# A change to a kernel

A Trainium2 kernel in Tile for eight cores. Each change is traced through the code before it is run; then its result is given, and at the end why.

## The inputs

From the reference program:

~~~python
D_MODEL = 2048
BATCH = 1
SEQ = 256
DEPTH = 2
S5_WIDTH = D_MODEL // 2
S5_GROUP = 16
S5_GROUPS = S5_WIDTH // S5_GROUP
S5_STATE = 64
RET_WIDTH = D_MODEL // 2
RET_HEADS = 4
RET_HEAD_DIM = RET_WIDTH // RET_HEADS
RET_CHUNK = 128
RET_ROPE_THETA = 10000.0
EVEN_IN_WIDTH = S5_WIDTH + 4 * RET_WIDTH
ATT_HEADS = 16
ATT_KV_HEADS = 4
ATT_HEAD_DIM = D_MODEL // ATT_HEADS
ATT_GROUP = ATT_HEADS // ATT_KV_HEADS
ATT_WINDOW = 128
ATT_BLOCK = 128
ROPE_THETA = 500000.0
ROPE_DIM = ATT_HEAD_DIM // 4
ODD_IN_WIDTH = (ATT_HEADS + 2 * ATT_KV_HEADS) * ATT_HEAD_DIM
D_FF = 4 * D_MODEL
N_EVEN = (DEPTH + 1) // 2
N_ODD = DEPTH // 2
DEEPNORM_ALPHA = (2 * DEPTH) ** 0.25
DEEPNORM_BETA = (8 * DEPTH) ** -0.25
LN_EPS = 1e-5
HEAD_NORM_EPS = 1e-6
NEG_INF = -1e30
kernel_name = 'hybrid_s5_retention_swa_encoder'
F32 = jnp.float32
~~~

## The kernel

This version passes the check below. Parts that the changes do not touch are left out, as marked.

~~~python
import math
from contextlib import ExitStack, contextmanager
import numpy as np
import ml_dtypes
import concourse.bass as bass
from concourse import mybir
from concourse.libnrt import PhysicalAddress, get_dma_mask_from_physical, logical_to_physical_core_id
F32 = mybir.dt.float32
BF = mybir.dt.bfloat16
ALU = mybir.AluOpType
ACT = mybir.ActivationFunctionType
AX = mybir.AxisListType
G8 = [list(range(8))]
ALL = ("core_a", "core_b", "hbm")
ALPHA = 4 ** 0.25
TWO_PI = 2 * math.pi
SAFE = 1 - 2e-7
MAGIC = 1.5 * 2 ** 23
def input_shard_spec():
    return {
        "mlp_w1": (None, None, ALL),
        "mlp_w2": (None, ALL, None),
        "s5_lambda_re": (None, None, ALL, None),
        "s5_lambda_im": (None, None, ALL, None),
        "s5_log_step": (None, None, ALL),
        "s5_b_re": (None, None, ALL, None, None),
        "s5_b_im": (None, None, ALL, None, None),
        "s5_c_re": (None, None, ALL, None, None),
        "s5_c_im": (None, None, ALL, None, None),
        "s5_d": (None, ALL, None),
        "s5_w_glu": (None, None, ALL),
        "s5_b_glu": (None, ALL),
        "ret_log_decay": (None, None, ("core_a", "core_b")),
        "odd_w_out": (None, ALL, None),
        "attn_sink": (None, ALL),
    }
def _consts():
    p = np.arange(128)
    cols = {}
    cols["J"] = (p[:, None] // 8 == p[None, :] // 8).astype(np.float32) / 2048.0
    kt = np.zeros((128, 72))
    r = np.arange(4)
# ... lines 43 to 48 left out
    fa = 1.0 / (500000.0 ** (np.arange(16, dtype=np.float32) / np.float32(16)))
    anga = fa.astype(np.float32)[:, None] * np.arange(256, dtype=np.float32)[None, :]
    arope = np.zeros((32, 512))
    arope[0:16, 0:256] = arope[16:32, 0:256] = np.cos(anga.astype(np.float64))
    arope[0:16, 256:] = -np.sin(anga.astype(np.float64))
    arope[16:32, 256:] = np.sin(anga.astype(np.float64))
    def pack(d, dt):
        o, f = 0, {}
        for k, v in d.items():
            f[k] = (o, o + v.shape[1])
            o += v.shape[1]
        return np.ascontiguousarray(np.concatenate(list(d.values()), axis=1).astype(dt)), f
# ... lines 61 to 76 left out
    fr = 1.0 / (10000.0 ** (np.arange(128, dtype=np.float32) / np.float32(128)))
    ang = fr.astype(np.float32)[:, None] * np.arange(256, dtype=np.float32)[None, :]
    rr = np.stack([np.cos(ang.astype(np.float64)), np.sin(ang.astype(np.float64))], axis=1)
    rr = np.ascontiguousarray(rr.astype(ml_dtypes.bfloat16))
    return arr, f, brr, b, rr, np.ascontiguousarray(arope.astype(np.float32))
def kernel(tc, ins, outs):
    nc = tc.nc
    with ExitStack() as st:
        st.enter_context(tc.manual_schedule())
        _body(tc, ins, outs, st)
def _body(tc, ins, outs, st):
    nc = tc.nc
    V, S, P, T, SY = nc.vector, nc.scalar, nc.gpsimd, nc.tensor, nc.sync
# ... lines 90 to 95 left out
    def tt(eng, o, a, b, op):
        return eng.tensor_tensor(out=o, in0=a, in1=b, op=op)
    cp = st.enter_context(tc.sbuf_pool(name="const", bufs=1))
    wp = st.enter_context(tc.sbuf_pool(name="weights", bufs=1))
    mp = st.enter_context(tc.sbuf_pool(name="comm", bufs=1))
    sp = st.enter_context(tc.sbuf_pool(name="small", bufs=2))
    pbig = st.enter_context(tc.psum_pool(name="pbig", bufs=1))
    pmm = st.enter_context(tc.psum_pool(name="pmm", bufs=2))
    pax = st.enter_context(tc.psum_pool(name="pax", bufs=2))
    x_in = ins["x"]
    cF = cp.tile([128, carr.shape[1]], F32, name="cF")
    cB = cp.tile([128, cbrr.shape[1]], BF, name="cB")
    rope = cp.tile([32, 512], F32, name="rope")
    def CF(k):
        return cF[:, cf[k][0]:cf[k][1]]
    def CB(k):
        return cB[:, cb[k][0]:cb[k][1]]
    ident = CB("I")
    wA = wp.tile([128, 16, 1024], BF, name="wA", tag="wA")
    wB0 = wp.tile([128, 16, 512], BF, name="wB0", tag="wB0")
    scr = wp.tile([128, 2, 2048], BF, name="scr", tag="wB1")
    xown = cp.tile([128, 2, 256], BF, name="xown")
    gb = cp.tile([128, 2, 4, 256], BF, name="gb")
    gam, bet = gb[:, 0], gb[:, 1]
    ngam = cp.tile([128, 4, 256], BF, name="ngam")
    sink = cp.tile([128, 2], BF, name="sink")
    eps5 = cp.tile([128, 1], F32, name="eps5")
    mhalf = cp.tile([128, 2], F32, name="mhalf")
    halfpi = cp.tile([128, 1], F32, name="halfpi")
    nlog16 = cp.tile([128, 1], F32, name="nlog16")
    warm = cp.tile([128, 1], F32, name="warm")
    xcur = [cp.tile([128, 256], F32, name=f"xcur{b}") for b in range(2)]
    a2s = [[mp.tile([128, 1024], BF, name=f"a2s{b}{h}") for h in range(2)] for b in range(2)]
    a2r = [[mp.tile([128, 1024], BF, name=f"a2r{b}{h}") for h in range(2)] for b in range(2)]
    ags = [mp.tile([128, 256], BF, name=f"ags{b}") for b in range(2)]
    agr = [[[mp.tile([128, 8, 128], BF, name=f"agr{g}{b}{h}") for h in range(2)] for b in range(2)] for g in range(1)]
    yall = mp.tile([128, 8, 256], BF, name="yall")
    yall2 = [yall]
    hT = [mp.tile([128, 8, 128], BF, name=f"hT{b}") for b in range(2)]
    def kview(b, kt):
        c, h = kt // 2, kt % 2
        return agr[cur["g"]][b][h][:, :, c * 16:c * 16 + 16]
    KORD = [2 * c + h for h in range(2) for c in range(8)]
    def bigs():
        return [pbig.tile([128, 512], F32, name=f"big{n}", tag=f"big{n}") for n in range(4)]
    def evac_bank(b, n, ps):
        o = a2s[b][n // 2][:, (n % 2) * 512:(n % 2) * 512 + 512]
        if n % 2:
            S.copy(out=o, in_=ps[:])
        else:
            V.tensor_copy(out=o, in_=ps[:])
    cur = {"g": 0}
    PIECES = [(0, slice(0, 1024)), (1, slice(0, 1024))]
    FINE = [(0, slice(0, 1024)), (1, slice(0, 512)), (1, slice(512, 1024))]
    @contextmanager
    def stage(a2a=(PIECES, PIECES), ag=(), split=False, fewer=0):
        outs_ = [a2r[b][h][:, cs] for b, p in enumerate(a2a) for h, cs in p] + list(ag)
        n = len(outs_) - (0 if split else len(a2a[0]) - 1) - fewer
        with tc.collective(replica_groups=G8, shared_outs=outs_, sems=n, stream="st") as cc:
            cur["cc"], cur["sems"] = cc, list(cc.sems)
            yield
    def cast(pairs, kind, pat):
        cc, sem = cur["cc"], cur["sems"].pop(0)
        inc = 0
        for o, i in pairs:
            inc += cc.remote_dma_broadcast_einops(o, i, remote_sem=sem, **{kind: pat})
        cc.wait_inc(sem, inc, acquire=[o for o, _ in pairs])
    def send(b, pieces=PIECES, split=False):
        pr = [(a2r[b][h][:, cs], a2s[b][h][:, cs]) for h, cs in pieces]
        for g in ([pr] if b == 0 and not split else [[x] for x in pr]):
            cast(g, "rearrange", "R (S t) f -> S (R t) f")
    def pair_send(cc, sem, dst, src):
        for arm in tc.SwitchCoreId([mybir.EngineType.Pool], n=256):
            here = int(arm) % 128
            there = logical_to_physical_core_id(arm.logical ^ 1, arm.node_id_4)
            pa = PhysicalAddress.from_phys(there)
            mask = get_dma_mask_from_physical(here, there)
            assert mask == 0xFFFF and pa.rid == arm.pa.rid
            cc.remote_dma(dst, src, remote_sem=sem, pid=pa.pnc, routing_id=pa.rid, dma_engine_mask=mask)
    def warm_pe(n, src=None, big=None):
        w = (pbig if big else pmm).tile([128, 512], F32, name="w", tag=big or "mm")
        r = yall[:, 0:2, :].rearrange("p a x -> p (a x)") if src is None else src
        for _ in range(n):
            T.matmul(out=w[:], lhsT=r[:, 0:128], rhs=r, start=True, stop=True)
    def warm_sqrt():
        S.activation(out=warm[:], in_=eps5[:], func=ACT.Abs_reciprocal_sqrt)
    lnst = [{}, {}]
    def ln_p(b, cs):
        L = lnst[b]
        if 0 in cs:
            L["pr"] = (pbig if b else pax).tile([128, 256], F32, name="pr", tag="big1" if b else "aux")
        pr = L["pr"]
        es0 = cb["Es"][0]
        for c in cs:
            T.matmul(out=pr[:], lhsT=cB[:, es0 + 7 - c:es0 + 135 - c],
                     rhs=a2r[b][c // 4][:, (c % 4) * 256:(c % 4) * 256 + 256], start=(c == 0), stop=(c == 7))
    def ln_a(b, li, done=0):
        L = lnst[b]
        ln_p(b, range(done, 8))
        pr = L["pr"]
        z = sp.tile([128, 256], F32, name="z")
        xprev = xown[:, b, :] if li == 0 else xcur[b][:]
        s12 = sp.tile([128, 2], F32, name="s12")
        V.scalar_tensor_tensor(out=z[:], in0=xprev, scalar=ALPHA, in1=pr[:], op0=ALU.mult, op1=ALU.add,
                               accum_out=s12[:, 0:1])
        junk = sp.tile([128, 256], F32, name="junk")
        S.activation(out=junk[:], in_=z[:], func=ACT.Square, accum_out=s12[:, 1:2])
        zg = sp.tile([128, 256], F32, name="zg")
        tt(V, zg[:], z[:], gam[:, li, :], ALU.mult)
        L["s12"], L["zg"] = s12, zg
    def ln_b(b, li, final=False):
        L = lnst[b]
        pst = pax.tile([128, 2], F32, name="pst", tag="aux")
        T.matmul(out=pst[:, 0:2], lhsT=CF("J"), rhs=L["s12"][:], start=True, stop=True)
        var = sp.tile([128, 1], F32, name="var")
        V.tensor_scalar(out=var[:], in0=pst[:, 0:1], scalar1=pst[:, 0:1], scalar2=pst[:, 1:2], op0=ALU.mult, op1=ALU.subtract)
        rstd = sp.tile([128, 1], F32, name="rstd")
        S.activation(out=rstd[:], in_=var[:], func=ACT.Abs_reciprocal_sqrt, bias=eps5[:], scale=-1.0)
        if final:
            tz = sp.tile([128, 256], F32, name="tz")
            V.scalar_tensor_tensor(out=tz[:], in0=ngam[:, li, :], scalar=pst[:, 0:1], in1=L["zg"][:], op0=ALU.mult, op1=ALU.add)
            V.scalar_tensor_tensor(out=ags[b][:], in0=tz[:], scalar=rstd[:], in1=bet[:, li, :], op0=ALU.mult, op1=ALU.add)
            return
        mean = sp.tile([128, 1], F32, name="mean")
        tzb = sp.tile([128, 256], BF, name="tzb")
        V.scalar_tensor_tensor(out=tzb[:], in0=ngam[:, li, :], scalar=pst[:, 0:1], in1=L["zg"][:], op0=ALU.mult, op1=ALU.add)
        dr = sp.tile([128, 128], BF, name="dr")
        V.tensor_scalar_mul(out=dr[:], in0=ident, scalar1=rstd[:])
        V.tensor_copy(out=mean[:], in_=pst[:, 0:1])
        L["tzb"], L["dr"], L["rstd"], L["mean"] = tzb, dr, rstd, mean
    def ln_c(b, li):
        L = lnst[b]
        for h in range(2):
            cs = slice(h * 128, (h + 1) * 128)
            pt = pax.tile([128, 128], F32, name="pt", tag="aux")
            T.matmul(out=pt[:], lhsT=bet[:, li, cs], rhs=ident, start=True, stop=False)
            T.matmul(out=pt[:], lhsT=L["tzb"][:, cs], rhs=L["dr"][:], start=False, stop=True)
            o = ags[b][:, cs].rearrange("p (c t) -> p c t", c=8)
            i = pt[:].rearrange("p (t c) -> p c t", c=8)
            if h == 0:
                V.tensor_copy(out=o, in_=i)
            else:
                S.copy(out=o, in_=i)
    def ln_x(b, li):
        L = lnst[b]
        V.scalar_tensor_tensor(out=L["zg"][:], in0=ngam[:, li, :], scalar=L["mean"][:], in1=L["zg"][:], op0=ALU.mult, op1=ALU.add)
        V.scalar_tensor_tensor(out=xcur[b][:], in0=L["zg"][:], scalar=L["rstd"][:], in1=bet[:, li, :],
                               op0=ALU.mult, op1=ALU.add)
    def gather(b):
        for h in range(2):
            cast([(agr[cur["g"]][b][h][:], ags[b][:, h * 128:(h + 1) * 128])], "repeat", "R p f -> S p R f")
    AGR = [[agr[0][b][h][:] for b in range(2) for h in range(2)]]
    parts = [[slice(0, 64), slice(64, 128)], [slice(32 * i, 32 * i + 32) for i in range(4)]]
    A2A, REP = dict(rearrange="R (S t) f -> S (R t) f"), dict(repeat="R p f -> S p R f")
    def issue(pairs, how, sem):
        return sum(cur["cc"].remote_dma_broadcast_einops(o, i, remote_sem=sem, **how) for o, i in pairs)
    def store(b):
        ov = out[0, b * 128:(b + 1) * 128, :].rearrange("(r t) (c f) -> (t c) r f", r=8, c=8)
        for n, ps in enumerate(parts[b]):
            (S if b and n % 2 else SY).dma_start(out=ov[ps], in_=yall2[b][ps])
    def mlp1(w1t, hooks):
        for half in range(2):
            for b in range(2):
                ph = pmm.tile([128, 4, 128], F32, name="ph", tag="mm")
                for h in range(2):
                    for i in range(4):
                        for kt in range(h, 16, 2):
                            T.matmul(out=ph[:, i, :], lhsT=w1t[half][:, kt, i * 128:(i + 1) * 128], rhs=kview(b, kt),
                                     start=(i == 0 and kt == 0), stop=(i == 3 and kt == 15))
                        f = hooks.pop((half, b, h, i), None)
                        if f is not None:
                            f()
                rl = sp.tile([128, 4, 128], F32, name="rl")
                S.activation(out=rl[:], in_=ph[:], func=ACT.Relu)
                tt(V, hT[b][:, half * 4:half * 4 + 4, :], rl[:], rl[:], ALU.mult)
    def col_block(b, n, lhs, rhs):
        ps = pbig.tile([128, 512], F32, name=f"big{n}", tag=f"big{n}")
        for k, (l, r) in enumerate(zip(lhs, rhs)):
            T.matmul(out=ps[:], lhsT=l, rhs=r[:, n * 512:(n + 1) * 512], start=(k == 0), stop=(k == len(lhs) - 1))
        evac_bank(b, n, ps)
    def mlp2(b, n, w2t):
        col_block(b, n, [hT[b][:, k, :] for k in range(8)], [w2t[k // 4][:, k % 4, :] for k in range(8)])
    w1in = ins["mlp_w1"].rearrange("l (kt p) c -> l p kt c", p=128)
    w2in = ins["mlp_w2"].rearrange("l (kt p) c -> l p kt c", p=128)
    def w1_piece(wt, l, c0, q, after, k0=0, k1=16):
        V.tensor_copy(out=wt[0:1, k0, c0:c0 + 1], in_=after)
        SY.dma_start(out=wt[:, k0:k1, c0:c0 + 256], in_=w1in[l, :, k0:k1, 256 * q:256 * q + 256])
    with tc.sbuf_pool(name="ph0", bufs=1) as p0:
        wo0 = p0.tile([128, 2, 2048], BF, name="wo0")
        wglu = p0.tile([128, 8, 128], BF, name="wglu")
        xT = p0.tile([128, 16, 256], BF, name="xT")
        rcs = p0.tile([128, 2, 256], BF, name="rcs")
        lamc = p0.tile([24, 2, 64], BF, name="lamc")
        bb = p0.tile([128, 2, 8, 16], BF, name="bb")
        cnat = p0.tile([128, 2, 2, 64], BF, name="cnat")
        rld = p0.tile([128, 2], BF, name="rld")
        dsb = p0.tile([48, 128], BF, name="dsb")
        bgl = p0.tile([128, 1], BF, name="bgl")
        bz = p0.tile([128, 2, 8, 48], BF, name="bz")
        Eg = p0.tile([128, 4, 132], BF, name="Eg")
        kd2 = p0.tile([48, 8, 16, 7], BF, name="kd2")
        Eg2 = p0.tile([128, 4, 224], BF, name="Eg2")
        Hs = p0.tile([128, 8, 2, 64], BF, name="Hs")
        dd = p0.tile([128, 2, 256], F32, name="dd")
        def pt_(shape, dt, name, **kw):
            return p0.tile(shape, dt, name=name, **kw)
        P.iota(dd[:], pattern=[[-128, 2], [1, 256]], base=0, channel_multiplier=-1,
               allow_small_or_imprecise_dtypes=True)
        spid = SY.partition_id()
        k0 = cf["kt"][0]
        first = SY.snap((spid % 2) * 8, min_val=0, max_val=8)
        korder = [first, SY.snap(8 - first, min_val=0, max_val=8)]
        S.dma_start(out=cB[:, 0:128], in_=c16[:, 0:128])
        S.dma_start(out=rld[:], in_=ins["ret_log_decay"][0, :, 0].unsqueeze(0).broadcast_to([128, 2]))
        S.dma_start(out=lamc[16:24, :, :], in_=ins["s5_log_step"][0].rearrange("d g -> g d").unsqueeze(2).broadcast_to([8, 2, 64]))
        for i, k in enumerate(("s5_lambda_re", "s5_lambda_im")):
            S.dma_start(out=lamc[8 * i:8 * i + 8, :, :], in_=ins[k][0].rearrange("d g p -> g d p"))
        for b in range(2):
            for h in range(2):
                SY.dma_start(out=a2s[b][h][:], in_=x_in[0, b * 128:(b + 1) * 128, bass.ds(korder[h] * 128, 1024)])
        V.memset(eps5[:], 1e-5)
        S.activation(out=warm[:], in_=eps5[:], func=ACT.Exp)
        P.dma_start(out=cF[:, k0:], in_=c32[:, k0:])
        for i, k in enumerate(("s5_b_re", "s5_b_im")):
            for d in range(2):
                (SY if i and d else P).dma_start(out=bb[64 * d:64 * d + 64, i, :, :], in_=ins[k][0, d].rearrange("g p c -> p g c"))
        for i, k in enumerate(("s5_c_re", "s5_c_im")):
            P.dma_start(out=cnat[:, i, :, :], in_=ins[k][0].rearrange("d g c p -> (g c) d p"))
# ... lines 324 to 338 left out
        SY.dma_start(out=wo0[:, 1, :], in_=wo_in[bass.ds(spid * 128 + 1024, 128), :])
        for i, k in enumerate(("ln_g", "ln_b")):
            for t in range(4):
                SY.dma_start(out=gb[8 * t:8 * t + 8, i, :, :], in_=ins[k].rearrange("l i (c f) -> c (l i) f", c=8))
        half_s = [a2s[0][0][:], a2s[0][1][:, 0:512]]
        half_r = [agr[0][0][0][:].rearrange("p a x -> p (a x)"), agr[0][0][1][:, 0:4, :].rearrange("p a x -> p (a x)")]
        blk = ExitStack()
        cc0 = blk.enter_context(tc.collective(replica_groups=G8, shared_outs=[yall[:]] + half_r, sems=3, stream="g00"))
        vpid = V.partition_id()
        own = vpid % 2
# ... lines 349 to 356 left out
        V.tensor_scalar_max(out=dec[:], in0=dd[:], scalar1=0.0)
        V.tensor_scalar_min(out=dec2[:], in0=dd[:], scalar1=0.0)
        V.scalar_tensor_tensor(out=gl[:], in0=rld[:], scalar=-1.0, in1=rld[:], op0=ALU.mult, op1=ALU.max)
        V.tensor_scalar_mul(out=gln[:], in0=gl[:, 0:1], scalar1=-1.0)
# ... lines 361 to 366 left out
        S.activation(out=dec[:], in_=dec[:], func=ACT.Exp, scale=gln[:], bias=nlog16[:])
        S.activation(out=dec2[:], in_=dec2[:], func=ACT.Exp, scale=gl[:, 1:2])
        pl = pax.tile([128, 24], BF, name="pl", tag="aux")
        T.transpose(out=pl[:], in_=lamc[:].rearrange("g d p -> g (d p)"), identity=cB[0:24, 0:24])
        ptx = []
        for b in range(2):
            for hf in range(2):
                pt = pbig.tile([128, 8, 128], BF, name="ptx", tag=f"big{2 * b + hf}")
                for i in range(8):
                    T.transpose(out=pt[:, i, :], in_=a2s[b][hf][:, i * 128:(i + 1) * 128], identity=ident)
                ptx.append((pt, xT[:, hf * 8:hf * 8 + 8, b * 128:(b + 1) * 128]))
        warm_pe(6, zsrc)
        lam = pt_([128, 16], F32, "lam")
        V.tensor_copy(out=lam[:], in_=pl[:, 0:16])
        stp = pt_([128, 8], F32, "stp")
        S.activation(out=stp[:], in_=pl[:, 16:24], func=ACT.Exp)
        S.copy(out=ptx[0][1], in_=ptx[0][0][:])
        lim = lam[:, 8:16]
        lre = pt_([128, 8], F32, "lre")
        den = pt_([128, 8], F32, "den")
        u1 = pt_([128, 8], F32, "u1")
        V.tensor_scalar_min(out=lre[:], in0=lam[:, 0:8], scalar1=-1e-4)
# ... lines 389 to 391 left out
        V.scalar_tensor_tensor(out=tu[:], in0=lim, scalar=1.0 / TWO_PI, in1=stp[:], op0=ALU.mult, op1=ALU.mult)
# ... lines 393 to 395 left out
        V.tensor_scalar(out=tur[:], in0=tu[:], scalar1=MAGIC, scalar2=-MAGIC, op0=ALU.add, op1=ALU.add)
# ... lines 397 to 404 left out
        S.activation(out=mg[:], in_=mg[:], func=ACT.Exp)
        S.activation(out=m4_[:], in_=al[:], func=ACT.Exp, scale=4.0)
        S.activation(out=ta[:], in_=al[:], func=ACT.Tanh, scale=0.5)
# ... lines 408 to 414 left out
        V.reciprocal(out=den[:], in_=den[:])
        V.tensor_scalar(out=rA[:], in0=aA[:], scalar1=MAGIC, scalar2=-MAGIC, op0=ALU.add, op1=ALU.add)
# ... lines 417 to 420 left out
        V.scalar_tensor_tensor(out=rA[:], in0=aA[:], scalar=-1.0, in1=aA[:], op0=ALU.mult, op1=ALU.max)
        tt(V, lid[:], lim, den[:], ALU.mult)
        S.activation(out=csA[:, 1], in_=aA[:], func=ACT.Sin, scale=TWO_PI * SAFE)
        S.activation(out=csA[:, 0], in_=rA[:], func=ACT.Sin, scale=-TWO_PI * SAFE, bias=halfpi[:])
        s1 = pt_([128, 8], F32, "s1")
        s2 = pt_([128, 8], F32, "s2")
        S.activation(out=s2[:], in_=tu[:], func=ACT.Sin, scale=math.pi)
        S.activation(out=s1[:], in_=tu[:], func=ACT.Sin, scale=TWO_PI * SAFE)
        S.copy(out=ptx[3][1], in_=ptx[3][0][:])
        em = pt_([128, 8], F32, "em")
        V.tensor_scalar(out=em[:], in0=ta[:], scalar1=-1.0, scalar2=1.0, op0=ALU.mult, op1=ALU.add)
        V.reciprocal(out=em[:], in_=em[:])
        V.scalar_tensor_tensor(out=em[:], in0=em[:], scalar=2.0, in1=ta[:], op0=ALU.mult, op1=ALU.mult)
# ... lines 434 to 436 left out
        BE = scr[:, 0, 0:1024].rearrange("p (i g c j) -> p i g c j", i=2, g=8, c=16)
        CE = scr[:, 0, 1024:2048].rearrange("p (i g c j) -> p i g c j", i=2, g=8, c=16)
# ... lines 439 to 453 left out
        def bc(a):
            return a.unsqueeze(2).broadcast_to(w4)
        tq = [a2r[i // 2][i % 2][:, 0:512].rearrange("p (g c j) -> p g c j", g=8, c=16) for i in range(4)]
        tt(V, tq[1], bc(pwi[:, 1]), BE[:, 1], ALU.mult)
        tt(V, tq[3], bc(pwi[:, 1]), BE[:, 0], ALU.mult)
# ... lines 459 to 492 left out
        W = pt_([128, 2, 8, 80], BF, "W")
        pu = pbig.tile([128, 256], F32, name="pu", tag="big0")
        for kt in range(16):
            T.matmul(out=pu[:], lhsT=wA[:, kt, 0:128], rhs=xT[:, kt, :], start=(kt == 0), stop=(kt == 15))
        uj = pt_([128, 4, 64], BF, "uj")
        S.copy(out=uj[:], in_=pu[:].rearrange("p (n j) -> p j n", j=4))
        pw1 = [pax.tile([128, 4, 128], BF, name="pw1", tag="aux") for i in range(2)]
        for i in range(2):
            for a in range(4):
                T.transpose(out=pw1[i][:, a, :], in_=W1[:, i, 2 * a:2 * a + 2].rearrange("p g c j -> p (g c j)"), identity=ident)
        pcn = pax.tile([128, 2, 128], BF, name="pcn", tag="aux")
        for i in range(2):
            T.transpose(out=pcn[:, i, :], in_=cnat[:, i, :, :].rearrange("q d p -> q (d p)"), identity=ident)
        pU = pbig.tile([128, 4, 64], F32, name="pU", tag="big1")
# ... lines 507 to 510 left out
        U = pt_([128, 4, 64], BF, "U")
        Ur = pt_([128, 4, 64], BF, "Ur")
        S.copy(out=W1T[:, 0], in_=pw1[0][:])
        cc_ = pt_([128, 2, 8, 16], BF, "cc_")
        S.copy(out=cc_[:].rearrange("p i g c -> p (i g c)"), in_=pcn[:].rearrange("p i x -> p (i x)"))
        for i in range(2):
            P.tensor_copy(out=CE[:, i], in_=cc_[:, i].unsqueeze(3).broadcast_to(w4))
# ... lines 518 to 520 left out
        V.tensor_scalar(out=rB[:], in0=aB[:], scalar1=MAGIC, scalar2=-MAGIC, op0=ALU.add, op1=ALU.add)
        tt(V, aB[:], aB[:], rB[:], ALU.subtract)
        V.tensor_copy(out=W1T[:, 1], in_=pw1[1][:])
        S.copy(out=U[:], in_=pU[:])
        V.tensor_copy(out=Ur[:], in_=U[:, :, ::-1])
        S.activation(out=rB[:], in_=aB[:], func=ACT.Abs)
        S.activation(out=csB[:, 1], in_=aB[:], func=ACT.Sin, scale=TWO_PI * SAFE)
# ... lines 528 to 543 left out
        V.scalar_tensor_tensor(out=pz[:, 1].rearrange(fl), in0=v3[:].rearrange(fl), scalar=-1.0, in1=v4[:].rearrange(fl),
                               op0=ALU.mult, op1=ALU.subtract)
# ... lines 546 to 549 left out
        def lag0(i, fa, fb):
            y1 = pt_(x3, F32, f"y1{i}")
            y2 = pt_(x3, F32, f"y2{i}")
            tt(P, y1[:], cc_[:, 0], fa[:].unsqueeze(2).broadcast_to(x3), ALU.mult)
            tt(P, y2[:], cc_[:, 1], fb[:].unsqueeze(2).broadcast_to(x3), ALU.mult)
            tt(P, W[:, i, :, 64:80], y1[:], y2[:], ALU.add)
# ... lines 556 to 560 left out
        def qk_proj(w0, d):
            if d == 0:
                pq.append(pmm.tile([128, 2, 256], F32, name="pq", tag="mm"))
            for kt in range(8):
                T.matmul(out=pq[-1][:, d, :], lhsT=wA[:, kt, w0 + 128 * d:w0 + 128 * d + 128], rhs=xT[:, kt, :],
                         start=(d == 0 and kt == 0), stop=False, skip_group_check=True)
        rcb = rcs[:, 0, :].unsqueeze(1).broadcast_to([128, 2, 256])
        rsb = rcs[:, 1, :].unsqueeze(1).broadcast_to([128, 2, 256])
# ... lines 569 to 572 left out
        def rot(i):
            tt(V, e1[:], qb[i][:], rcb, ALU.mult)
            tt(V, e2[:], qb[i][:], rsb, ALU.mult)
            tt(V, qkr[i][:, 0], e1[:, 0], e2[:, 1], ALU.subtract)
            tt(V, qkr[i][:, 1], e1[:, 1], e2[:, 0], ALU.add)
        pS = [pbig.tile([128, 4, 2, 64], F32, name=f"pS{h}", tag=f"big{2 + h}") for h in range(2)]
        Sb = [pt_([128, 4, 2, 64], BF, f"Sb{h}") for h in range(2)]
        for h in range(2):
            hs = slice(64 * h, 64 * h + 64)
            for a in range(4):
                for i in range(2):
                    T.matmul(out=pS[h][0:64, a, i, :], lhsT=W1T[hs, i, a, 0:64], rhs=U[hs, a, :], start=True, stop=True)
                    T.matmul(out=pS[h][64:128, a, i, :], lhsT=W1T[hs, i, a, 64:128], rhs=Ur[hs, a, :], start=True, stop=True)
            S.copy(out=Sb[h][:], in_=pS[h][:])
            if h == 0:
                S.activation(out=csB[:, 0], in_=rB[:], func=ACT.Sin, scale=-TWO_PI * SAFE, bias=halfpi[:])
        m4 = [128, 4, 2, 64]
        def mod(h, hook=None):
            fl = "p g a n -> p (g a n)"
            cosb = csB[:, 0, h::2].unsqueeze(2).broadcast_to(m4)
# ... lines 593 to 601 left out
            V.tensor_tensor_scan(out=hh[:].rearrange(fl), data0=data0[:, h].rearrange(fl), data1=gg[:].rearrange(fl),
                                 initial=0.0, op0=ALU.mult, op1=ALU.add)
            if hook is not None:
                hook()
            mC = pt_(m4, BF, f"mC{h}")
# ... lines 607 to 615 left out
        def states(h, mC, mD, eng, los):
            for lo, hi in ((l, l + 64) for l in los):
                dst = slice(1, 64) if lo == 0 else slice(62, None, -1)
                tt(eng, Hs[lo:hi, h::2, 0, dst], mC[lo:hi, :, 0, 0:63], mD[lo:hi, :, 1, 0:63], ALU.subtract)
                tt(eng, Hs[lo:hi, h::2, 1, dst], mC[lo:hi, :, 1, 0:63], mD[lo:hi, :, 0, 0:63], ALU.add)
        def taps(q):
            pk = pax.tile([48, 4, 80], F32, name="pk", tag="aux")
            for g in range(4):
                for i in range(2):
                    T.matmul(out=pk[:, g], lhsT=bz[:, i, 4 * q + g, :], rhs=W[:, i, 4 * q + g], start=(i == 0), stop=(i == 1))
            pkv = pk[:, :, 0:64].rearrange("p g (c s) -> p g c s", c=16)
            gs = slice(4 * q, 4 * q + 4)
            S.copy(out=kd2[0:16, gs, :, 3], in_=pk[0:16, :, 64:80])
            S.copy(out=kd2[0:16, gs, :, 4:7], in_=pkv[0:16, :, :, 0:3])
            S.copy(out=kd2[32:48, gs, :, 0:3], in_=pkv[32:48, :, :, 1:4])
            return lambda: tt(V, kd2[32:48, gs, :, 3], pk[32:48, :, 64:80], dI[32:48, gs], ALU.add)
        pv = []
        def v_proj():
            pv.append(pbig.tile([128, 2, 256], F32, name="pv", tag="big0"))
            for b in range(2):
                for kt in range(8):
                    T.matmul(out=pv[0][:, b, :], lhsT=xT[:, kt, b * 128:(b + 1) * 128], rhs=wA[:, kt, 640:896],
                             start=(b == 0 and kt == 0), stop=False, skip_group_check=True)
        def half(i, p):
            o = half_s[0][:, 512 * i:512 * i + 512] if i < 2 else half_s[1]
            S.copy(out=o, in_=p[:].rearrange("p a x -> p (a x)"))
# ... lines 642 to 656 left out
        S.activation(out=warm[:], in_=eps5[:], func=ACT.Gelu_apprx_tanh)
# ... lines 658 to 664 left out
        mod(1, lambda: [f() for f in adds])
        cc0.wait_inc(cc0.sems[0], 16, acquire=[half_r[0]])
        cc0.wait_inc(cc0.sems[1], 16, acquire=[half_r[1]])
        pgt_ = pbig.tile([128, 2, 128], F32, name="pgt", tag="big1")
        pgt = [pgt_[:, b] for b in range(2)]
        def add_half(p, r, o):
            f = "p a x -> p (a x)"
            T.matmul(out=p[:].rearrange(f), lhsT=ident, rhs=r, start=False, stop=True, skip_group_check=True)
            S.copy(out=o[:], in_=p[:])
        def g_proj(b):
            for kt in range(16):
                T.matmul(out=pgt[b], lhsT=xT[:, kt, b * 128:(b + 1) * 128], rhs=wA[:, kt, 896:1024],
                         start=(kt == 0), stop=(kt == 15))
# ... lines 678 to 681 left out
        ptp = pbig.tile([128, 256], F32, name="ptp", tag="big3")
        e30 = cb["E3"][0]
        for h in range(2):
            for jr in range(4):
                o0 = e30 + 132 * h + 3 - jr
                T.matmul(out=ptp[:], lhsT=cB[0:48, o0:o0 + 128], rhs=kd2[:, h::2, :, jr:jr + 4],
                         start=(h == 0 and jr == 0), stop=(h == 1 and jr == 3))
        pY = pbig.tile([128, 4, 64], F32, name="pY", tag="big2")
        for a in range(4):
            for i in range(2):
                T.matmul(out=pY[0:64, a, :], lhsT=W[:, i, 2 * a, 0:64], rhs=Hs[:, 2 * a, i, :],
                         start=(a == 0 and i == 0), stop=False)
        toep = pt_([128, 4, 64], BF, "toep")
        S.copy(out=toep[:].rearrange("p g x -> p (g x)"), in_=ptp[:])
        rot(0)
        rot(1)
        for a in range(4):
            T.matmul(out=pY[0:64, a, :], lhsT=toep[0:64, a, :], rhs=U[0:64, a, :], start=False, stop=(a == 3))
        for a in range(4):
            for i in range(2):
                T.matmul(out=pY[64:128, a, :], lhsT=W[:, i, 2 * a + 1, 0:64], rhs=Hs[:, 2 * a + 1, i, :],
                         start=(a == 0 and i == 0), stop=False)
        for a in range(4):
            T.matmul(out=pY[64:128, a, :], lhsT=toep[64:128, a, :], rhs=U[64:128, a, :], start=False, stop=(a == 3))
        Y = pt_([128, 4, 64], BF, "Y")
        S.copy(out=Y[:], in_=pY[:])
        pY2 = pbig.tile([128, 4, 64], F32, name="pY2", tag="big3")
        for j in range(4):
# ... lines 710 to 713 left out
        S.activation(out=yT[:].rearrange("p (n j) -> p j n", j=4), in_=pY2[:], func=ACT.Gelu_apprx_tanh)
        vv = pt_([128, 2, 256], BF, "vv")
        add_half(pv[0], half_r[1], vv)
        inc = cc0.remote_dma_broadcast_einops(yall[:], yT[:], remote_sem=cc0.sems[2], repeat="R p f -> S p R f")
        cc0.wait_inc(cc0.sems[2], inc, acquire=[yall[:]])
        blk.close()
        st0 = ExitStack()
        st0.enter_context(stage(ag=AGR[0], split=True))
        def next_stage(**kw):
            st0.close()
            st0.enter_context(stage(**kw))
        V.tensor_copy(out=wB0[0:1, 0, 256:257], in_=yT[0:1, 0:1])
# ... lines 726 to 731 left out
        V.tensor_scalar_mul(out=hb[:], in0=bgl[:], scalar1=0.5)
        yh = pt_([128, 256], BF, "yh")
        V.tensor_scalar_mul(out=yh[:], in0=yT[:], scalar1=0.5)
        pp = [pt_([128, 256], BF, f"pp{j}") for j in range(2)]
        for jb in range(2):
            psc = (pmm if jb == 0 else pax).tile([128, 256], F32, name="psc", tag="mm" if jb == 0 else "aux")
# ... lines 738 to 744 left out
        def gate(b):
            S.activation(out=tg[b][:], in_=pgt[b], func=ACT.Tanh, scale=0.5)
        def gate_v(b):
            V.scalar_tensor_tensor(out=sg[b][:], in0=tg[b][:], scalar=1.0, in1=pgt[b], op0=ALU.add, op1=ALU.mult)
# ... lines 749 to 752 left out
        for b in range(2):
            po.append((pmm if b == 0 else pax).tile([128, 256], F32, name="po", tag="mm" if b == 0 else "aux"))
# ... lines 755 to 761 left out
        V.tensor_scalar_add(out=rt[:], in0=mv[:, :, 1], scalar1=1e-6)
        tt(P, rt[:], rt[:], mhalf[:], ALU.pow)
        gate(1)
        pgl = pbig.tile([128, 256], F32, name="pgl", tag="big2")
# ... lines 766 to 768 left out
        S.activation(out=sgm[:], in_=pgl[:], func=ACT.Tanh, bias=hb[:], scale=0.5)
# ... lines 770 to 780 left out
        V.scalar_tensor_tensor(out=s5o[:], in0=sgm[:], scalar=1.0, in1=yh[:], op0=ALU.add, op1=ALU.mult)
        warm_pe(1, zsrc)
        wB1 = wp.tile([128, 16, 512], BF, name="wB1", tag="wB1")
        ptr = pax.tile([128, 2, 128], BF, name="ptr", tag="aux")
# ... lines 785 to 787 left out
        V.tensor_copy(out=reto[:], in_=ptr[:].rearrange("p b x -> p (b x)"))
        for b in range(2):
            for n in range(4):
                if (b, n) == (1, 2):
                    w1_piece(wB1, 0, 0, 2, a2s[1][0][0:1, 1023:1024], 0, 8)
                if (b, n) == (1, 3):
                    ln_p(0, range(4))
                    ln_a(0, 0, 4)
                col_block(b, n, [t[:, b * 128:(b + 1) * 128] for t in (s5o, reto)], [wo0[:, 0, :], wo0[:, 1, :]])
            send(b, split=True)
            ls = slice(0, 1) if b == 0 else slice(1, 4)
            P.tensor_scalar(out=ngam[:, ls], in0=gam[:, ls], scalar1=-1.0, scalar2=0.0, op0=ALU.mult, op1=ALU.add)
    with tc.sbuf_pool(name="ph1", bufs=1, reuse_waits="tile") as p1:
        agr.append([[p1.tile([128, 8, 128], BF, name=f"agr1{b}{h}") for h in range(2)] for b in range(2)])
        AGR.append([agr[1][b][h][:] for b in range(2) for h in range(2)])
        yall2.append(p1.tile([128, 8, 256], BF, name="yall2"))
        w2a = wp.tile([128, 8, 2048], BF, name="w2a", tag="wA")
        woi = p1.tile([128, 16, 512], BF, name="woi")
        woo = p1.tile([128, 2, 2048], BF, name="woo")
        w1b = p1.tile([128, 16, 1024], BF, name="w1b")
        oin = ins["odd_w_in"][0].rearrange("(kt p) c -> p kt c", p=128)
        kv = (spid // 2) * 128
        def overlap_ln(li, w, early, mid, end, follow):
            early()
            warm_pe(w)
            ln_b(0, li)
            ln_p(1, range(4))
            warm_pe(2)
            ln_c(0, li)
            gather(0)
            mid()
            ln_a(1, li, 4)
            def second():
                ln_c(1, li)
                gather(1)
                next_stage(**follow)
                for b in range(2):
                    ln_x(b, li)
                end()
            return {(0, 0, 0, 1): lambda: ln_b(1, li), (0, 0, 0, 3): second}
        sent = [ags[b][0:1, 255:256] for b in range(2)]
        def loads_end():
            w1_piece(wB1, 0, 256, 3, sent[1])
            V.memset(w2a[0:1, 0, 0:1], 0.0)
            for n in range(4):
                SY.dma_start(out=w2a[:, :, 512 * n:512 * n + 512], in_=w2in[0, :, :, 512 * n:512 * n + 512])
            SY.dma_start(out=woi[:, :, 0:256], in_=oin[:, :, bass.ds(spid * 256, 256)])
            SY.dma_start(out=woi[:, :, 256:384], in_=oin[:, :, bass.ds(kv + 2048, 128)])
        hook = overlap_ln(0, 2, lambda: None,
                          lambda: w1_piece(wB1, 0, 0, 2, sent[0], 8, 16), loads_end, dict(a2a=(PIECES, FINE), ag=AGR[1]))
        attm = p1.tile([128, 2, 256], BF, name="attm")
        P.memset(attm[:], 0.0)
        P.affine_select(out=attm[:, 0, :], in_=attm[:, 0, :], pattern=[[-1, 256]], compare_op=ALU.is_ge,
                        fill=-1e30, base=128, channel_multiplier=1)
        P.affine_select(out=attm[:, 1, :], in_=attm[:, 1, :], pattern=[[1, 256]], compare_op=ALU.is_ge,
                        fill=-1e30, base=0, channel_multiplier=-1)
        w2t = (w2a[:, 0:4, :], w2a[:, 4:8, :])
        mlp1((wB0, wB1), hook)
        cur["g"] = 1
        w2b = [wp.tile([128, 4, 2048], BF, name=f"w2b{i}", tag=f"wB{i}") for i in range(2)]
        for n in range(4):
            mlp2(0, n, w2t)
        send(0)
        V.tensor_copy(out=woi[0:1, 0, 384:385], in_=a2s[0][1][0:1, 1023:1024])
        SY.dma_start(out=woi[:, :, 384:512], in_=oin[:, :, bass.ds(kv + 2560, 128)])
        mlp2(1, 0, w2t)
        mlp2(1, 1, w2t)
        ln_a(0, 1)
        mlp2(1, 2, w2t)
        ln_b(0, 1)
        mlp2(1, 3, w2t)
        send(1, FINE)
        ln_c(0, 1)
        gather(0)
        warm_pe(3)
        qkT = p1.tile([128, 4, 256], BF, name="qkT")
        vt = p1.tile([128, 2, 128], BF, name="vt")
        tm2 = p1.tile([32, 3, 128], F32, name="tm2")
        hdsc = 128 ** -0.5
        snk = p1.tile([128, 2], F32, name="snk")
        V.tensor_copy(out=snk[:], in_=sink[:])
        qsc = {}
        def proj(b, i, ps, part=slice(0, 16)):
            for kt in KORD[part]:
                T.matmul(out=ps, lhsT=woi[:, kt, i * 128:(i + 1) * 128], rhs=kview(b, kt),
                         start=(kt == 0), stop=(kt == 15))
        A8, B8 = slice(0, 8), slice(8, 16)
        def rotary_a(b, lo, ps, eng=None):
            n = ps.shape[1]
            bs_ = slice(b * 128, (b + 1) * 128)
            if eng is V:
                V.tensor_copy(out=qkT[:, lo:lo + n, bs_], in_=ps)
            else:
                S.copy(out=qkT[:, lo:lo + n, bs_], in_=ps)
            rt_ = p1.tile([32, n, 128], F32, name=f"rt{b}{lo}")
            ac = rope[:, b * 128:(b + 1) * 128].unsqueeze(1).broadcast_to([32, n, 128])
            tt(V, rt_[:], ps[0:32], ac, ALU.mult)
            return rt_
        def rotary_p(b, lo, n):
            bs_ = slice(b * 128, (b + 1) * 128)
            ppm = pax.tile([32, n, 128], F32, name="ppm", tag="aux")
            T.matmul(out=ppm[:], lhsT=cB[0:32, cb["P"][0]:cb["P"][1]], rhs=qkT[0:32, lo:lo + n, bs_], start=True, stop=True)
            return ppm
        def rotary_b(b, lo, rt_, ppm):
            n = ppm.shape[1]
            bs_ = slice(b * 128, (b + 1) * 128)
            as_ = rope[:, 256 + b * 128:256 + (b + 1) * 128].unsqueeze(1).broadcast_to([32, n, 128])
            tt(V, tm2[:, 0:n], ppm[:], as_, ALU.mult)
            tt(V, qkT[0:32, lo:lo + n, bs_], rt_[:], tm2[:, 0:n], ALU.add)
        def values(b):
            pv_ = pbig.tile([128, 128], F32, name="pv_", tag=f"big{1 + 2 * b}")
            proj(b, 3, pv_[:])
            vT = p1.tile([128, 128], BF, name=f"vT{b}")
            S.copy(out=vT[:], in_=pv_[:])
            return vT
        def values_t(b, vT):
            ptv = pax.tile([128, 128], BF, name="ptv", tag="aux")
            T.transpose(out=ptv[:], in_=vT[:], identity=ident)
            S.copy(out=vt[:, b, :], in_=ptv[:])
        def scores(b):
            psA = (pmm if b else pbig).tile([128, 2, 256], F32, name="psA", tag="mm" if b else "big0")
            for h in range(2):
                T.matmul(out=psA[:, h, :], lhsT=ident, rhs=attm[:, b, :], start=True, stop=False)
                T.matmul(out=psA[:, h, :], lhsT=qkT[:, h, b * 128:(b + 1) * 128], rhs=qkT[:, 2, :], start=False, stop=True)
            att[b]["ps"] = psA
        def smax(b):
            psA = att[b]["ps"]
            mx = p1.tile([128, 2], F32, name=f"mx{b}")
            V.tensor_reduce(out=mx[:], in_=psA[:], axis=AX.X, op=ALU.max)
            att[b]["mx"] = mx
        def sexp(b):
            psA, mx = att[b]["ps"], att[b]["mx"]
            nmx = p1.tile([128, 2], F32, name=f"nmx{b}")
            V.scalar_tensor_tensor(out=nmx[:], in0=mx[:], scalar=-hdsc, in1=nsnk[:], op0=ALU.mult, op1=ALU.min)
            sums = p1.tile([128, 2], F32, name=f"sums{b}")
            es = p1.tile([128, 2], F32, name=f"es{b}")
            pe = p1.tile([128, 2, 256], BF, name=f"pe{b}")
# ... lines 925 to 931 left out
        nsnk = p1.tile([128, 2], F32, name="nsnk")
        V.tensor_scalar_mul(out=nsnk[:], in0=sink[:], scalar1=-1.0)
        oT = p1.tile([128, 2, 256], BF, name="oT")
        att = [{}, {}]
        ln_a(1, 1)
        warm_pe(3)
        ln_b(1, 1)
        pqa = pmm.tile([128, 3, 128], F32, name="pqa", tag="mm")
        proj(0, 0, pqa[:, 0, :])
        ln_c(1, 1)
        gather(1)
        next_stage(ag=AGR[0])
        ln_x(0, 1)
        ln_x(1, 1)
        V.tensor_copy(out=woo[0:1, 0, 0:1], in_=agr[1][1][1][0:1, 0, 0:1])
# ... lines 947 to 949 left out
        S.activation(out=warm[:], in_=eps5[:], func=ACT.Exp)
        for i in (1, 2):
            proj(0, i, pqa[:, i, :])
        def normalise(b):
            sums, es = att[b]["sums"], att[b]["es"]
            tt(V, sums[:], sums[:], es[:], ALU.add)
            V.reciprocal(out=sums[:], in_=sums[:])
            dg = p1.tile([128, 2, 128], BF, name=f"dg{b}")
            for h in range(2):
                V.tensor_scalar_mul(out=dg[:, h, :], in0=ident, scalar1=sums[:, h:h + 1])
            att[b]["dg"] = dg
        def turn(b):
            pe, dg = att[b]["pe"], att[b]["dg"]
            pT = p1.tile([128, 2, 2, 128], BF, name=f"pT{b}")
            for h in range(2):
                ptp = pax.tile([128, 2, 128], F32, name="ptp", tag="aux")
                for kb in range(2):
                    T.matmul(out=ptp[:, kb, :], lhsT=pe[:, h, kb * 128:(kb + 1) * 128], rhs=dg[:, h, :], start=True, stop=True)
                S.copy(out=pT[:, h], in_=ptp[:])
            att[b]["pT"] = pT
        def heads(b):
            pT = att[b]["pT"]
            poT = pmm.tile([128, 2, 128], F32, name="poT", tag="mm")
            for h in range(2):
                for kb in range(2):
                    T.matmul(out=poT[:, h, :], lhsT=vt[:, kb, :], rhs=pT[:, h, kb, :], start=(kb == 0), stop=(kb == 1))
            V.tensor_copy(out=oT[:, :, b * 128:(b + 1) * 128], in_=poT[:])
        def wout(b, n0, n1):
            for n in range(n0, n1):
                col_block(b, n, [oT[:, h, b * 128:(b + 1) * 128] for h in range(2)], [woo[:, h, :] for h in range(2)])
        r0 = rotary_a(0, 0, pqa[:])
        pkb = pbig.tile([128, 1, 128], F32, name="pkb", tag="big3")
# ... lines 982 to 988 left out
        pqb = pmm.tile([128, 2, 128], F32, name="pqb", tag="mm")
# ... lines 990 to 1003 left out
        scores(1)
        smax(1)
        heads(0)
        warm_pe(3, big="big3")
        sexp(1)
        wout(0, 0, 2)
        normalise(1)
        wout(0, 2, 4)
        send(0)
        turn(1)
        warm_sqrt()
        warm_pe(2, yall[:, 0:2, :].rearrange("p a x -> p (a x)"))
        heads(1)
        wout(1, 0, 2)
        cur["g"] = 0
        ln_a(0, 2)
        wout(1, 2, 4)
        send(1)
        def loads_w2b():
            w1_piece(w1b, 1, 768, 3, sent[1])
            for i in range(2):
                V.memset(w2b[i][0:1, 0, 0:1], 0.0)
            for n in range(4):
                for i in range(2):
                    SY.dma_start(out=w2b[i][:, :, 512 * n:512 * n + 512], in_=w2in[1, :, 4 * i:4 * i + 4, 512 * n:512 * n + 512])
        hook = overlap_ln(2, 3, lambda: None,
                          lambda: w1_piece(w1b, 1, 512, 2, sent[0]), loads_w2b,
                          dict(a2a=(PIECES, FINE), ag=[yall2[b][ps] for b in range(2) for ps in parts[b]], fewer=2))
        w1t = (w1b[:, :, 0:512], w1b[:, :, 512:1024])
        mlp1(w1t, hook)
        for n in range(4):
            mlp2(0, n, w2b)
        send(0)
        mlp2(1, 0, w2b)
        mlp2(1, 1, w2b)
        ln_a(0, 3)
        mlp2(1, 2, w2b)
        ln_b(0, 3, True)
        for h in range(2):
            ps = (pbig if h == 0 else pmm).tile([128, 256], F32, name="last", tag="big3" if h == 0 else "mm")
            for k in range(8):
                c0 = 1536 + 256 * h
                T.matmul(out=ps[:], lhsT=hT[1][:, k, :], rhs=w2b[k // 4][:, k % 4, c0:c0 + 256], start=(k == 0), stop=(k == 7))
            S.copy(out=a2s[1][1][:, 512 + 256 * h:768 + 256 * h], in_=ps[:])
        cc, sems = cur["cc"], cur["sems"]
        pairs = [(a2r[1][h][:, cs], a2s[1][h][:, cs]) for h, cs in FINE]
        y0 = [(yall2[0][ps], ags[0][ps]) for ps in parts[0]]
        n0 = issue(pairs[:2], A2A, sems[0])
        cc.wait_inc(sems[0], n0, acquire=[o for o, _ in pairs[:2]])
        n2 = issue(y0[:1], REP, sems[2])
        n1 = issue(pairs[2:], A2A, sems[1])
        cc.wait_inc(sems[1], n1, acquire=[pairs[2][0]])
        n2 += issue(y0[1:], REP, sems[2])
        cc.wait_inc(sems[2], n2, acquire=[o for o, _ in y0])
        store(0)
        ln_a(1, 3)
        ln_b(1, 3, True)
        for sem, ps in zip(sems[3:], parts[1]):
            n = issue([(yall2[1][ps], ags[1][ps])], REP, sem)
            cc.wait_inc(sem, n, acquire=[yall2[1][ps]])
        store(1)
        st0.close()
~~~

## The check

Each version is built for the chip and then run in the instruction-level simulator with its race detector on. The run must end, and the outputs must be finite and agree with the reference within bounds. A version can fail by a data race, a semaphore race, a deadlock, NaN or inf, wrong values, a read of memory that it has not written, or a refusal by the build. The simulator fills memory that was never written with NaN and refuses most reads of bytes that still belong to an earlier tile. Tile gives a tile its slot at its first write; tiles of one tag take their slots in the order in which the code first writes them, while other ready work may be reordered; a deadlock over slots is found when the kernel is built.

## Change 1, to the kernel above

~~~diff
--- before.py
+++ after.py
@@ -127,6 +127,7 @@
     xcur = [cp.tile([128, 256], F32, name=f"xcur{b}") for b in range(2)]
     a2s = [[mp.tile([128, 1024], BF, name=f"a2s{b}{h}") for h in range(2)] for b in range(2)]
     a2r = [[mp.tile([128, 1024], BF, name=f"a2r{b}{h}") for h in range(2)] for b in range(2)]
+    agf = [mp.tile([128, 256], BF, name=f"agf{b}") for b in range(2)]
     ags = [mp.tile([128, 256], BF, name=f"ags{b}") for b in range(2)]
     agr = [[[mp.tile([128, 8, 128], BF, name=f"agr{g}{b}{h}") for h in range(2)] for b in range(2)] for g in range(1)]
     yall = mp.tile([128, 8, 256], BF, name="yall")
@@ -146,6 +147,7 @@
             V.tensor_copy(out=o, in_=ps[:])
     cur = {"g": 0}
     PIECES = [(0, slice(0, 1024)), (1, slice(0, 1024))]
+    LAST = [(0, slice(0, 1024)), (1, slice(0, 768)), (1, slice(768, 1024))]
     FINE = [(0, slice(0, 1024)), (1, slice(0, 512)), (1, slice(512, 1024))]
     @contextmanager
     def stage(a2a=(PIECES, PIECES), ag=(), split=False, fewer=0):
@@ -214,7 +216,7 @@
         if final:
             tz = sp.tile([128, 256], F32, name="tz")
             V.scalar_tensor_tensor(out=tz[:], in0=ngam[:, li, :], scalar=pst[:, 0:1], in1=L["zg"][:], op0=ALU.mult, op1=ALU.add)
-            V.scalar_tensor_tensor(out=ags[b][:], in0=tz[:], scalar=rstd[:], in1=bet[:, li, :], op0=ALU.mult, op1=ALU.add)
+            V.scalar_tensor_tensor(out=agf[b][:], in0=tz[:], scalar=rstd[:], in1=bet[:, li, :], op0=ALU.mult, op1=ALU.add)
             return
         mean = sp.tile([128, 1], F32, name="mean")
         tzb = sp.tile([128, 256], BF, name="tzb")
@@ -245,7 +247,7 @@
         for h in range(2):
             cast([(agr[cur["g"]][b][h][:], ags[b][:, h * 128:(h + 1) * 128])], "repeat", "R p f -> S p R f")
     AGR = [[agr[0][b][h][:] for b in range(2) for h in range(2)]]
-    parts = [[slice(0, 64), slice(64, 128)], [slice(32 * i, 32 * i + 32) for i in range(4)]]
+    parts = [[slice(0, 128)], [slice(32 * i, 32 * i + 32) for i in range(4)]]
     A2A, REP = dict(rearrange="R (S t) f -> S (R t) f"), dict(repeat="R p f -> S p R f")
     def issue(pairs, how, sem):
         return sum(cur["cc"].remote_dma_broadcast_einops(o, i, remote_sem=sem, **how) for o, i in pairs)
@@ -268,13 +270,15 @@
                 rl = sp.tile([128, 4, 128], F32, name="rl")
                 S.activation(out=rl[:], in_=ph[:], func=ACT.Relu)
                 tt(V, hT[b][:, half * 4:half * 4 + 4, :], rl[:], rl[:], ALU.mult)
-    def col_block(b, n, lhs, rhs):
+    def col_block(b, n, lhs, rhs, mid=None):
         ps = pbig.tile([128, 512], F32, name=f"big{n}", tag=f"big{n}")
         for k, (l, r) in enumerate(zip(lhs, rhs)):
+            if mid and k == len(lhs) // 2:
+                mid()
             T.matmul(out=ps[:], lhsT=l, rhs=r[:, n * 512:(n + 1) * 512], start=(k == 0), stop=(k == len(lhs) - 1))
         evac_bank(b, n, ps)
-    def mlp2(b, n, w2t):
-        col_block(b, n, [hT[b][:, k, :] for k in range(8)], [w2t[k // 4][:, k % 4, :] for k in range(8)])
+    def mlp2(b, n, w2t, mid=None):
+        col_block(b, n, [hT[b][:, k, :] for k in range(8)], [w2t[k // 4][:, k % 4, :] for k in range(8)], mid)
     w1in = ins["mlp_w1"].rearrange("l (kt p) c -> l p kt c", p=128)
     w2in = ins["mlp_w2"].rearrange("l (kt p) c -> l p kt c", p=128)
     def w1_piece(wt, l, c0, q, after, k0=0, k1=16):
@@ -1028,17 +1032,16 @@
                     SY.dma_start(out=w2b[i][:, :, 512 * n:512 * n + 512], in_=w2in[1, :, 4 * i:4 * i + 4, 512 * n:512 * n + 512])
         hook = overlap_ln(2, 3, lambda: None,
                           lambda: w1_piece(w1b, 1, 512, 2, sent[0]), loads_w2b,
-                          dict(a2a=(PIECES, FINE), ag=[yall2[b][ps] for b in range(2) for ps in parts[b]], fewer=2))
+                          dict(a2a=(PIECES, LAST), ag=[yall2[b][ps] for b in range(2) for ps in parts[b]], fewer=1))
         w1t = (w1b[:, :, 0:512], w1b[:, :, 512:1024])
         mlp1(w1t, hook)
         for n in range(4):
             mlp2(0, n, w2b)
         send(0)
         mlp2(1, 0, w2b)
-        mlp2(1, 1, w2b)
-        ln_a(0, 3)
+        mlp2(1, 1, w2b, lambda: ln_a(0, 3))
+        ln_b(0, 3, True)
         mlp2(1, 2, w2b)
-        ln_b(0, 3, True)
         for h in range(2):
             ps = (pbig if h == 0 else pmm).tile([128, 256], F32, name="last", tag="big3" if h == 0 else "mm")
             for k in range(8):
@@ -1046,20 +1049,18 @@
                 T.matmul(out=ps[:], lhsT=hT[1][:, k, :], rhs=w2b[k // 4][:, k % 4, c0:c0 + 256], start=(k == 0), stop=(k == 7))
             S.copy(out=a2s[1][1][:, 512 + 256 * h:768 + 256 * h], in_=ps[:])
         cc, sems = cur["cc"], cur["sems"]
-        pairs = [(a2r[1][h][:, cs], a2s[1][h][:, cs]) for h, cs in FINE]
-        y0 = [(yall2[0][ps], ags[0][ps]) for ps in parts[0]]
-        n0 = issue(pairs[:2], A2A, sems[0])
-        cc.wait_inc(sems[0], n0, acquire=[o for o, _ in pairs[:2]])
-        n2 = issue(y0[:1], REP, sems[2])
-        n1 = issue(pairs[2:], A2A, sems[1])
-        cc.wait_inc(sems[1], n1, acquire=[pairs[2][0]])
-        n2 += issue(y0[1:], REP, sems[2])
-        cc.wait_inc(sems[2], n2, acquire=[o for o, _ in y0])
+        pairs = [(a2r[1][h][:, cs], a2s[1][h][:, cs]) for h, cs in LAST]
+        n0 = issue(pairs[:1], A2A, sems[0]) + issue([(yall2[0][:], agf[0][:])], REP, sems[0])
+        cc.wait_inc(sems[0], n0, acquire=[pairs[0][0], yall2[0][:]])
+        for sem, p in zip(sems[1:3], pairs[1:]):
+            n = issue([p], A2A, sem)
+            cc.wait_inc(sem, n, acquire=[p[0]])
+        S.copy(out=yall2[0][0:1, 0, 0:1], in_=yall2[0][0:1, 0, 0:1])
         store(0)
         ln_a(1, 3)
         ln_b(1, 3, True)
         for sem, ps in zip(sems[3:], parts[1]):
-            n = issue([(yall2[1][ps], ags[1][ps])], REP, sem)
+            n = issue([(yall2[1][ps], agf[1][ps])], REP, sem)
             cc.wait_inc(sem, n, acquire=[yall2[1][ps]])
         store(1)
         st0.close()
~~~

### Trace

1. Hunks in order.
 - `agf`: two new `[128, 256]` BF tiles in the `comm` pool (512 B per partition each, 1024 B in all).
 - `LAST`: pieces of `a2r[1]`: half 0 columns 0:1024, half 1 columns 0:768 and 768:1024.
 - `ln_b` with `final`: output goes to `agf[b]` instead of `ags[b]`.
 - `parts[0]`: one slice of 128 partitions instead of two of 64; used by `store(0)` and by the `ag` list.
 - `col_block`/`mlp2`: optional `mid()` called halfway through a group on bank `big{n}`.
 - Last stage: `LAST`, `fewer=1`.
 - Schedule: `ln_a(0, 3)` inside the `big1` group, then `ln_b(0, 3, True)` before `mlp2(1, 2, w2b)`.
 - Tail: sends regrouped over `sems[0..2]`, a one-element in-place `S.copy` on `yall2[0]`, and `agf[1]` as the source of the last four sends.

2. Space. Growth is 1024 B, and the limit may be near, so the sum is attempted for the `ph1` phase. `weights`: 32768 + 16384 + 16384 = 65536. `comm`: 8192 (a2s) + 8192 (a2r) + 1024 (ags) + 8192 (agr) + 4096 (yall) + 4096 (hT) = 33792, now 34816. `small`: 4·1024 + 512 + 256 + 2048 + 4·32 = 7040, doubled 14080. `const` without `cF` and `cB`: 2048 + 1024 + 4096 + 2048 + 2048 + 6·32 = 11456. That makes 125888.
 `ph1` large tiles: 8192 + 4096 + 16384 + 8192 + 32768 = 69632. The attention tiles that are printed (`attm`, `qkT`, `vt`, `tm2`, `vT`, `pe`, `dg`, `pT`, `oT`) add 1024 + 2048 + 512 + 1536 + 512 + 2048 + 1024 + 2048 + 1024 = 11776, small ones about 320, and the `rt` tiles perhaps 3072. That is about 84800, so about 210700 before the constants.
 The Trainium skill's SBUF page gives about 208 KiB usable, 212992 B. `cF` holds at least `J` and `kt` (800 B), and `cB` at least `I`, `Es`, `E3` and `P` (about 1120 B). That gives roughly 212600. The true widths are in the left-out part of `_consts`, and so are some `rt` calls; the total cannot be formed. A refusal for space stays possible and open, not shown.

3. Semaphore count. `outs_` now has 2 (`PIECES`) + 3 (`LAST`) + 1 (`yall2[0]`) + 4 (`yall2[1]`) = 10. `n = 10 - (2 - 1) - 1 = 8`. `send(0)` makes one `cast` of both pairs, which pops one and leaves 7. The tail uses `sems[0]`, `sems[1:3]` and `sems[3:]`, where `zip(sems[3:], parts[1])` pairs indices 3, 4, 5, 6 with four slices. All 7 are used once; none is missing or idle.

4. Does every shared output get acquired? `a2r[0]` both halves by `send(0)`; `a2r[1][0]` and `yall2[0][:]` by the wait on `sems[0]`; the two slices of `a2r[1][1]` by `sems[1]` and `sems[2]`; the four slices of `yall2[1]` in the loop. The declared `yall2[0][slice(0, 128)]` covers the same bytes as `yall2[0][:]`. Ten for ten.

5. Could the wait on `sems[0]` be met by the wrong increments? Two transfers raise it, and `n0` is the sum of both `issue` results. The skill's DMA page warns about two DMAs in flight on one semaphore when a wait is for a part; only the full total is waited for here, and nothing else raises `sems[0]`. Both acquired regions are then complete. Closed by `n0 = issue(pairs[:1], ...) + issue([...], REP, sems[0])`.

6. Sources of the sends. `a2s[1][0]` comes from `mlp2(1, 0)` and `mlp2(1, 1)` (columns 0:512 and 512:1024). In `a2s[1][1]`, `mlp2(1, 2)` writes 0:512, `last` h = 0 writes 512:768, and h = 1 writes 768:1024. Piece 0:768 needs the first two, piece 768:1024 the third. All are written in program order before `issue`.
 `agf[0]` is written by `ln_b(0, 3, True)` and `agf[1]` by `ln_b(1, 3, True)`, each before its send. Does any final reader still look at `ags`? `y0` is removed, and the loop now reads `agf[1][ps]`. `gather` and `sent` read `ags`, which `ln_c` still writes. No read is left on an unwritten name.

7. Shapes. `agf[0][:]` `[128, 256]` into `yall2[0][:]` `[128, 8, 256]` under `R p f -> S p R f` has the form of the `yT` to `yall` send. The `rearrange` with f = 768 keeps the partition dimension, 128 = 8·16; only the free width changes. `store(0)` runs once with `ov[0:128]` and `yall2[0][0:128]`, and `b = 0` selects `SY`.

8. The `mid` call. In `mlp2(1, 1)` the trips k = 0..3 write `big1`, then `ln_a(0, 3)` runs eight matmuls into `pr`, then k = 4..7 with `stop` at 7. Does `pr` clear the open group's bits? `pr` for b = 0 comes from `pax` with tag `aux`, while `big1` is in `pbig`; the pools need 4 + 2 + 2 = 8 banks. The skill's PSUM page confines a `first_mm` clear to the one bank written, so the partial sum in `big1` survives. Only TensorE touches `big1` until the evacuation.

9. Can the interleave stall for ever? TensorE at k = 4 waits for `a2r[0]`, which needs every core's `send(0)`. That send needs `mlp2(0, 0..3)`, earlier on every core. VectorE then makes `z` from `pr`; ScalarE squares `z`; the `S.copy` evacuating `big1` follows on ScalarE and needs only k = 7 on TensorE, which waits for neither `z` nor the square. No cycle.
 `ln_b(0, 3, True)` puts the `J` matmul after k = 7 and waits for `s12`; `s12` needs `pr`, which is complete. The `aux` slots: `pr`, then `pst`, two buffers, both released by VectorE and ScalarE reads. Also no cycle.

10. Tile rotation in `small`. Between `ln_a(0, 3)` and the last `V` read of `L["zg"]` in `ln_b(0, 3, True)` no other `zg` is written; `ln_a(1, 3)` comes after the sends and takes the next slot. `xcur[0]` was last written by `ln_x(0, 2)` in the hook `second`.

11. Order across cores at the tail. Every core issues the transfers for `sems[0]` before its wait, and those depend on `send(0)` and on local work only. The sends for `sems[1]` and `sems[2]` come after that wait, but no core's `sems[0]` needs them. If waits hold up the issuing queue, all still advance.

12. The added `S.copy` reads and writes `yall2[0][0:1, 0, 0:1]` in SBUF, BF, legal for ScalarE. Its bytes are written by remote transfers whose full count was acquired just above, and all senders to `yall2[0]` are in that count. `store(0)` reads the byte afterwards, so Tile orders the DMA behind the copy. The value is unchanged. Neighbours on ScalarE are the `last` copies before and the `Square` of `ln_a(1, 3)` after; nothing shared.

13. `ln_a(1, 3)` takes `pr` in `big1`, freed by the evacuation of `mlp2(1, 1)`. Column block c reads `a2r[1][c // 4]`: c = 0..3 under `sems[0]`, c = 4..6 (half 1, 0:768) under `sems[1]`, c = 7 under `sems[2]`. The boundary at 768 falls between blocks 6 and 7.

14. Weighing. Semaphores, acquires, bank use and sources all close. The riskiest new access is the in-place copy and store of `yall2[0]` after the joint wait, closed by `acquire=[pairs[0][0], yall2[0][:]]`. What stays open is the 1 KiB of step 2, close to the limit with the constants' widths unseen. The forecast is a pass, with a refusal for space as the main alternative.

Verdict before the run: it passes the check (chance of passing: 77 in 100).

### Result

The version passed the check.

## Why change 1 passed

A near version read memory that it had not written, or went out of bounds:

~~~text
concourse.bass_interp.WorkerFailure: Worker process crashed during simulation: 1 (exit code 1), 2 (exit code 1), 3 (exit code 1), 4 (exit code 1), 5 (exit code 1), 6 (exit code 1), 7 (exit code 1), 8 (exit code 1)
Worker 1 raised RuntimeError: Attempt to read data for sbuf tensor yall2_1427 (id: 163) accessed memory that's potentially conflicting with
- wglu_157 (line 289, id: 43)
- xT_158 (line 290, id: 44)
~~~

From that version to this one:

~~~diff
--- before.py
+++ after.py
@@ -1033,5 +1033,5 @@
         hook = overlap_ln(2, 3, lambda: None,
                           lambda: w1_piece(w1b, 1, 512, 2, sent[0]), loads_w2b,
-                          dict(a2a=(PIECES, LAST), ag=[yall2[b][ps] for b in range(2) for ps in parts[b]], fewer=2))
+                          dict(a2a=(PIECES, LAST), ag=[yall2[b][ps] for b in range(2) for ps in parts[b]], fewer=1))
         w1t = (w1b[:, :, 0:512], w1b[:, :, 512:1024])
         mlp1(w1t, hook)
@@ -1051,11 +1051,9 @@
         cc, sems = cur["cc"], cur["sems"]
         pairs = [(a2r[1][h][:, cs], a2s[1][h][:, cs]) for h, cs in LAST]
-        n0 = issue(pairs[:1], A2A, sems[0])
-        n2 = issue([(yall2[0][:], agf[0][:])], REP, sems[2])
-        cc.wait_inc(sems[2], n2, acquire=[yall2[0][:]])
-        n0 += issue(pairs[1:2], A2A, sems[0])
-        cc.wait_inc(sems[0], n0, acquire=[o for o, _ in pairs[:2]])
-        n1 = issue(pairs[2:], A2A, sems[1])
-        cc.wait_inc(sems[1], n1, acquire=[pairs[2][0]])
+        n0 = issue(pairs[:1], A2A, sems[0]) + issue([(yall2[0][:], agf[0][:])], REP, sems[0])
+        cc.wait_inc(sems[0], n0, acquire=[pairs[0][0], yall2[0][:]])
+        for sem, p in zip(sems[1:3], pairs[1:]):
+            n = issue([p], A2A, sem)
+            cc.wait_inc(sem, n, acquire=[p[0]])
         S.copy(out=yall2[0][0:1, 0, 0:1], in_=yall2[0][0:1, 0, 0:1])
         store(0)
~~~

The place most easily broken is the collective's semaphore count. `outs_` has 2 + 3 + 1 + 4 = 10 entries: `PIECES`, `LAST`, the single slice now in `parts[0]`, and the four of `parts[1]`. With `fewer=1`, `n` is 10 − 1 − 1 = 8. `send(0)` pops one, so `sems` holds 7 and `sems[3:]` holds 4, one for each slice of `parts[1]`. Every slice of `yall2[1]` is sent and acquired before `store(1)`.

The near version kept `fewer=2` with the shorter list. That gives 7, then 6 after the pop, and `sems[3:]` has 3. `zip(sems[3:], parts[1])` stops silently, so `slice(96, 128)` is neither sent nor waited for. `store(1)` still reads it.

The message fits. Only `yall2[1]` is named `yall2`; `yall2[0]` is `yall`. Its `ph1` bytes there still belong to the `ph0` tiles `wglu` and `xT`. The message does not name the reading instruction; it is likely the last DMA of `store(1)`.

The deciding rule comes from the code, `zip` ending at its shorter list, and from the message's refusal of an earlier tile's bytes. The starting kernel was safe with `fewer=2` because it had 11 outputs: 11 − 1 − 2 = 8.

On a chip. No chip run of this version is shown, and a pass in the simulator leaves that open.

The trace in hindsight. The forecast was right. Step 3 decided it: 10 outputs, 8 semaphores, 7 after the pop, four left for four slices, "none is missing or idle". Recounted, that holds, and step 4's ten acquires also hold. No step that the verdict rests on is false. Step 9 slips in a detail: here `pr` and `pst` are read by VectorE alone, while ScalarE reads `z` and `var`; its finding of no cycle stands. Step 14 called the copy and store of `yall2[0]` the riskiest access; the near version's failure was on `yall2[1]`, guarded by the count of step 3. Step 2 rested partly on left-out lines and guessed the `rt` tiles and constants; the pass settles that the version fits. Step 11's conditional about waits holding the queue is not needed: `wait_inc` as called here executes nothing and orders later uses of the acquired buffers.

To carry over. When a change alters the length of a list from which semaphores are counted, recount the slots left after each pop and compare them with every `zip` over them: a short `zip` drops a send without an error while the later store still reads its slice.
